# A change to a kernel

A Trainium2 kernel in raw Bass. Each change is traced through the code before it is run; then its result is given, and at the end why.

## The inputs

From the reference program:

~~~python
D_MODEL = 1024
BATCH = 1
SEQ = 256
DEPTH = 2
N_A_LAYERS = DEPTH // 2
N_B_LAYERS = DEPTH - N_A_LAYERS
N_DENSE_LAYERS = (DEPTH + 1) // 2
N_MOE_LAYERS = DEPTH // 2
HGRN_EXPAND = 128
HGRN_HEADS = D_MODEL // HGRN_EXPAND
HGRN_DK = HGRN_EXPAND
HGRN_DV = D_MODEL // HGRN_HEADS
HGRN_CHUNK = 64
SWA_HEAD_DIM = 64
SWA_Q_HEADS = D_MODEL // SWA_HEAD_DIM
SWA_KV_HEADS = 4
SWA_GROUP = SWA_Q_HEADS // SWA_KV_HEADS
WINDOW = 128
REL_BUCKETS = 32
REL_MAX_DIST = 128
D_FF_DENSE = 2816
N_EXPERTS = 8
TOP_K = 2
D_FF_EXPERT = 3584
MOE_BLOCK = 256
NORM_EPS = 1e-6
kernel_name = 'hybrid_hgrn2_swa_yoco_moe'
_drawn_inputs = setup_inputs
def setup_inputs(seed: int = 0) -> dict:
    key = jax.random.key(seed)
    ks = jax.random.split(key, 24)
    D = D_MODEL
    f32 = jnp.float32
    def w(k, shape, fan_in):
        return jax.random.normal(k, shape, f32) * (fan_in ** -0.5)
    def gain(k, shape):
        return 1.0 + 0.05 * jax.random.normal(k, shape, f32)
    q_width = SWA_Q_HEADS * SWA_HEAD_DIM
    kv_width = 2 * SWA_KV_HEADS * SWA_HEAD_DIM
    return {
        'x': jax.random.normal(ks[0], (BATCH, SEQ, D), f32),
        'hgrn_w_in': w(ks[1], (N_A_LAYERS, D, 4 * D), D),
        'hgrn_lb': 0.1 * jax.random.normal(ks[2], (DEPTH + 1, D), f32),
        'hgrn_gnorm': gain(ks[3], (N_A_LAYERS, HGRN_DV)),
        'hgrn_w_out': w(ks[4], (N_A_LAYERS, D, D), D),
        'swa_w_q': w(ks[5], (N_B_LAYERS, D, q_width), D),
        'swa_q_gain': gain(ks[6], (N_B_LAYERS, SWA_HEAD_DIM)),
        'swa_sink': jax.random.normal(ks[7], (N_B_LAYERS, SWA_Q_HEADS), f32),
        'swa_w_o': w(ks[8], (N_B_LAYERS, q_width, D), q_width),
        'kv_norm': gain(ks[9], (D,)),
        'kv_w': w(ks[10], (D, kv_width), D),
        'k_gain': gain(ks[11], (SWA_HEAD_DIM,)),
        'rel_bias': 0.5 * jax.random.normal(ks[12], (REL_BUCKETS, SWA_Q_HEADS), f32),
        'attn_norm': gain(ks[13], (DEPTH, D)),
        'ffn_norm': gain(ks[14], (DEPTH, D)),
        'ffn_w_gate': w(ks[15], (N_DENSE_LAYERS, D, D_FF_DENSE), D),
        'ffn_w_up': w(ks[16], (N_DENSE_LAYERS, D, D_FF_DENSE), D),
        'ffn_w_down': w(ks[17], (N_DENSE_LAYERS, D_FF_DENSE, D), D_FF_DENSE),
        'moe_router': w(ks[18], (N_MOE_LAYERS, D, N_EXPERTS), D),
        'moe_w_gate': w(ks[19], (N_MOE_LAYERS, N_EXPERTS, D, D_FF_EXPERT), D),
        'moe_w_up': w(ks[20], (N_MOE_LAYERS, N_EXPERTS, D, D_FF_EXPERT), D),
        'moe_w_down': w(ks[21], (N_MOE_LAYERS, N_EXPERTS, D_FF_EXPERT, D), D_FF_EXPERT),
    }
def setup_inputs(seed=0):
    import zlib
    import numpy as np
    out = dict(_drawn_inputs(seed))
    spreads = {}
    factors = {}
    for name, (base, spread) in spreads.items():
        noise = np.random.default_rng([zlib.crc32(name.encode()), seed]).standard_normal(out[name].shape)
        drawn = base * np.exp(spread * noise) if base else spread * noise
        out[name] = jnp.asarray(drawn.astype(out[name].dtype))
    for name, factor in factors.items():
        out[name] = (out[name] * factor).astype(out[name].dtype)
    return out
~~~

## The kernel

This version passes the check below. Parts that the changes do not touch are left out, as marked.

~~~python
import math
from contextlib import ExitStack
import numpy as np
import concourse.bass as bass
from concourse import mybir
P = 128
D = 1024
KT = D // P
T = 256
TT = T // P
HEADS, HD = 8, 128
CH = 64
NCH = T // CH
QH, KVH, AD = 16, 4, 64
GRP = QH // KVH
WIN = 128
BUCKETS, MAX_DIST = 32, 128
FF = 2816
E, FE = 8, 3584
FKT = FE // P
EPS = 1e-6
MASKED = -1e30
CW = 2048
RAW, SPLIT = 6, 3
LEAD = 2
N_IN, N_OUT, N_FF, N_DOWN, N_K, N_Q, N_V, N_O = 16, 4, 2 * FF // 256, FF // 256, 1, 4, 1, 4
C_OUT = N_IN
C_FF = C_OUT + N_OUT
C_DOWN = C_FF + N_FF
C_KV = C_DOWN + N_DOWN
C_Q = C_KV + N_K
C_V = C_Q + N_Q
C_O = C_V + N_V
C_MOE = C_O + N_O
CAP, GRPS, GTOK = 96, 3, 32
SUPERS = ((0, 512), (2048, 384))
N_UP, N_DN = 4 * KT, FE // 256
UP_RING, DN_RING = RAW + 2, 7
MAX_ITEMS = 13
ROWS = 1408
ZERO_ROW = ROWS - 1
K_ID, K_ANTI, K_TRI, K_STRICT, K_IOTA, K_HOT, K_MASK, K_END = 0, 128, 256, 640, 768, 896, 1280, 1664
K_ZERO, K_ALL = K_END, K_END + D
# ... lines 44 to 66 left out
def build_program(nc, a, out):
    f32, f32r = mybir.dt.float32, mybir.dt.float32r
    i32, u32 = mybir.dt.int32, mybir.dt.uint32
    ALU, ACT, AX = mybir.AluOpType, mybir.ActivationFunctionType, mybir.AxisListType
    MUL, ADD, SUB = ALU.mult, ALU.add, ALU.subtract
    def plain(ap):
        return ap.bitcast(f32)
# ... lines 74 to 77 left out
    for part in (1, 0, 2, 3):
# ... lines 79 to 84 left out
    for half in range(2):
# ... lines 86 to 89 left out
    def up_source(e, i):
        sup, half, kt = i // (2 * KT), i // KT % 2, i % KT
        at, n = SUPERS[sup]
        w = a["moe_w_up"] if half else a["moe_w_gate"]
        return w[0][bass.ds(e, 1), P * kt:P * kt + P, at:at + 4 * n].rearrange("e p c -> p (e c)")
    def down_source(e, i):
        r = 256 * i
        return a["moe_w_down"][0][bass.ds(e, 1), r:r + 256, :].rearrange("e (p k) c -> p (e k) c", k=2)
    scratch = nc.dram_tensor("bias_rows", [QH, 3 * P], f32, kind="Internal").ap()
    slot_rows = nc.dram_tensor("slot_rows", [ROWS, D], f32, kind="Internal").ap()
    x_rows = slot_rows.rearrange("r (q d) -> (r q) d", q=4)
    ctx = ExitStack()
    with ctx:
        def sb(stack, name, shape, dt=f32):
            return stack.enter_context(nc.sbuf_tensor(name, shape, dt))
        def sem(name):
            return ctx.enter_context(nc.semaphore(name))
        raw = sb(ctx, "raw", [P, RAW, CW])
        h = sb(ctx, "h", [P, TT, D])
        with ExitStack() as over:
            early = sb(over, "early", [P, TT, 2, D])
        ht_hi = sb(ctx, "ht_hi", [P, KT, T], f32r)
        ht_lo = sb(ctx, "ht_lo", [P, KT, T], f32r)
        xs = sb(ctx, "xs", [P, TT, D])
        const = sb(ctx, "const", [P, K_END])
        vecs = sb(ctx, "vecs", [64, P])
        cols = sb(ctx, "cols", [P, 64])
        gain_row = sb(ctx, "gain_row", [P, D])
        gnorm = sb(ctx, "gnorm", [P, HD])
        qgain = sb(ctx, "qgain", [P, AD])
        kgain = sb(ctx, "kgain", [P, AD])
        sink = sb(ctx, "sink", [P, QH])
        rel = sb(ctx, "rel", [BUCKETS, QH])
        router = sb(ctx, "router", [P, KT, E])
        bias_row = sb(ctx, "bias_row", [QH, 3 * P])
# ... lines 125 to 140 left out
        w_hi = sb(dense, "w_hi", [P, SPLIT, CW], f32r)
        w_lo = sb(dense, "w_lo", [P, SPLIT, CW], f32r)
# ... lines 143 to 146 left out
        eT = sb(s, "eT", [P, HEADS, T])
# ... lines 148 to 227 left out
        banks = [ctx.enter_context(nc.psum_tensor(f"bank{i}", [P, 512], f32)) for i in range(8)]
# ... lines 229 to 231 left out
        split_ready = sem("split_ready")
        chunk_used = sem("chunk_used")
# ... lines 234 to 242 left out
        turned = sem("turned")
        turn_hi = sem("turn_hi")
        turn_free = sem("turn_free")
# ... lines 246 to 255 left out
        part_done = sem("part_done")
        fresh_turned = sem("fresh_turned")
        fresh_hi = sem("fresh_hi")
        fresh_lo = sem("fresh_lo")
        row_full = sem("row_full")
        row_ready = sem("row_ready")
        gate_scaled = sem("gate_scaled")
        ident_loaded = sem("ident_loaded")
        vecs_loaded = sem("vecs_loaded")
        first_full = sem("first_full")
        first_hi = sem("first_hi")
        first_lo = sem("first_lo")
        keys_ready = sem("keys_ready")
        q_normed = sem("q_normed")
        f_ready = sem("f_ready")
        lb_logit = sem("lb_logit")
        lb_exp = sem("lb_exp")
        ln_ready = sem("ln_ready")
        rel_ready = sem("rel_ready")
# ... lines 275 to 332 left out
        def proj_bank(c):
            return banks[c % 4] if c < 12 else banks[4 + c % 2]
        def split_view(buf, c, width):
            return buf[:, c % SPLIT, :].rearrange("p (k c) -> p k c", c=width)
        def up_slot(i):
            k = i % UP_RING
            return raw[:, (C_MOE + k) % RAW, :] if k < RAW else up_more[:, k - RAW, :]
        LOGIT_BANKS = ([banks[2], banks[3], banks[0]], [banks[4], banks[5], banks[1]])
        OUT_BANKS = [[banks[2], banks[3]], [banks[0], banks[4]]]
        TURN_ATT = 2 + HEADS + 4 + TT + 4 + 4 * KVH
        GROUPS = ((0, 0), (0, 1), (1, 0), (1, 1))
        FRESH_1 = [banks[4], banks[5], banks[2], banks[3]]
        FRESH_2 = {(0, 0): banks[6], (0, 1): banks[7], (1, 0): banks[4], (1, 1): banks[5]}
        LO_FFN, LO_KV, LO_Q = 4, 8, 12
        END_BANKS = [banks[1], banks[2], banks[5], banks[0]]
        TURN0 = TURN_ATT + 4
        @block.sync
        def _(sp):
            for t in range(TT):
# ... lines 352 to 361 left out
            for c, src in enumerate(stream):
# ... lines 363 to 365 left out
                if c == C_FF + 4:
                    rows = a["moe_router"][0].rearrange("(q m c i) e -> q m i c e", m=4, c=4, i=GTOK)
                    for m in range(4):
                        part = router[GTOK * m:GTOK * m + GTOK, :, :].rearrange("p (c q) e -> p q c e", c=4)
                        for q in range(2):
                            sp.dma_start(part[:, q], rows[q, m]).then_inc(router_loaded, 16)
                if c >= RAW:
                    sp.wait_ge(split_ready, c - RAW + 1)
                dst = raw[:, c % RAW, :].rearrange("p (k c) -> p k c", k=src.shape[1])
                if c == 0:
                    sp.dma_start(dst[:, 0:4, :], src[:, 0:4, :]).then_inc(first_full, 16)
                    sp.dma_start(dst[:, 4:8, :], src[:, 4:8, :]).then_inc(raw_full[0], 16)
                else:
                    sp.dma_start(dst, src).then_inc(raw_full[c % RAW], 16)
            def load_up(e, i, used):
                if used is not None:
                    sp.wait_ge(up_used, used)
                    sp.sem_inc(sp_pace, 1)
                src = up_source(e, i)
                sp.dma_start(up_slot(i)[:, 0:src.shape[1]], src).then_inc(up_full[i % UP_RING], 16)
            def load_down(e, i, used):
                if used is not None:
                    sp.wait_ge(dn_used, used)
                    sp.sem_inc(sp_pace, 1)
                dst = dn[:, i % DN_RING, :].rearrange("p (k c) -> p k c", k=2)
                sp.dma_start(dst, down_source(e, i)).then_inc(dn_full[i % DN_RING], 16)
            for i in range(RAW):
                sp.wait_ge(split_ready, C_MOE - RAW + i + 1)
                load_up(0, i, None)
            sp.wait_ge(chunk_used, C_MOE)
            sp.wait_ge(h_part, 3 * 4)
            for i in range(RAW, UP_RING):
# ... lines 398 to 402 left out
            def load_rows(n):
                sp.dma_start(xr[:, :, :], x_rows[bass.ds(n * 4 * CAP, 4 * CAP), :].rearrange("(j p) d -> p j d", p=P)).then_inc(xr_loaded, 16)
# ... lines 405 to 430 left out
            def then(ins):
                own[0] += 1
                ins.then_inc(pool_own, 1)
                pool.wait_ge(pool_own, own[0])
            def inverse_root(i):
                pool.wait_ge(stats_ready, TT * i)
                mine = tok_rstd[:, i - 1, :]
                then(nc.gpsimd.tensor_scalar(mine, tok_sum[:, i - 1, :], 1.0 / D, EPS, MUL, ADD))
                nc.gpsimd.tensor_tensor(mine, mine, minus_half[:, :], ALU.pow).then_inc(rstd_ready, 1)
# ... lines 440 to 482 left out
        def _(act):
# ... lines 484 to 486 left out
            def then(ins):
                own[0] += 1
                ins.then_inc(act_own, 1)
                act.wait_ge(act_own, own[0])
            def round_chunk(c, slot_raw, raw_count, slot):
                act.wait_ge(raw_full[slot_raw], raw_count)
                if not (isinstance(c, int) and c < SPLIT):
                    act.wait_ge(chunk_used, c - (SPLIT - 1))
                nc.scalar.activation(w_hi[:, slot, :], raw[:, slot_raw, :], ACT.Copy).then_inc(hi_ready, 1)
            def round_to(c_last):
                while nxt[0] <= c_last:
                    c = nxt[0]
                    round_chunk(c, c % RAW, 16 * (c // RAW + 1), c % SPLIT)
                    nxt[0] += 1
            def head_roots(at, n, width, count):
                act.wait_ge(ssq_ready, count)
                nc.scalar.activation(rstd[:, at:at + n], ssq[:, at:at + n], ACT.Sqrt, bias=eps[:, :], scale=1.0 / width).then_inc(root_ready, 1)
            def norm_stats(i, tiles=range(TT)):
                for t in tiles:
                    if i:
                        act.wait_ge(h_part, 4 * (i - 1) + 2 * t + 2)
                    nc.scalar.activation(xs[:, t, :], h[:, t, :], ACT.Square, accum_out=tok_sum[:, i, t:t + 1]).then_inc(stats_ready, 1)
            def fresh_round(hi, gain_at, turned_at, group):
                t, half = group
                act.wait_ge(fresh_turned, turned_at + 2 * t + half + 1)
                for k in range(4):
                    kt = 4 * half + k
                    ins = nc.scalar.activation(hi[:, kt, P * t:P * t + P], FRESH_2[group][:, P * k:P * k + P], ACT.Copy,
                                               scale=cols[:, gain_at + kt:gain_at + kt + 1])
                ins.then_inc(fresh_hi, 1)
            def turn_split(hi):
                for u in range(4):
                    act.wait_ge(turned, ta[0] + 1)
                    bank = turn[ta[0] % 2]
                    nc.scalar.activation(hi[:, 2 * u:2 * u + 2, :], bank[:, :].rearrange("p (k t) -> p k t", k=2),
                                         ACT.Copy).then_inc(turn_hi, 1)
                    ta[0] += 1
            act.dma_start(const[:, 0:P], a["shape_constants"][:, 0:P]).then_inc(ident_loaded, 16)
            for dst, src in ((vecs[0:16, :], a["attn_norm"].rearrange("l (r c) -> (l r) c", c=P)),
                             (vecs[16:32, :], a["ffn_norm"].rearrange("l (r c) -> (l r) c", c=P)),
                             (vecs[32:40, :], a["kv_norm"].rearrange("(r c) -> r c", c=P)),
                             (vecs[40:64, :], a["hgrn_lb"].rearrange("l (r c) -> (l r) c", c=P))):
                act.dma_start(dst, src).then_inc(vecs_loaded, 16)
            act.dma_start(const[:, P:K_HOT], a["shape_constants"][:, P:K_HOT]).then_inc(consts_loaded, 16)
            act.wait_ge(eps_ready, 1)
            nc.scalar.activation(warm[:, :], eps[:, :], ACT.Square)
            act.wait_ge(x_loaded[0], 16)
            norm_stats(0, [0])
            def round_x(pairs):
                for u in pairs:
                    act.wait_ge(fresh_turned, u + 1)
                    for k in range(2):
                        kt = 2 * u + k
                        ins = nc.scalar.activation(ht_hi[:, kt, :], FRESH_1[u][:, T * k:T * k + T], ACT.Copy,
                                                   scale=cols[:, kt:kt + 1])
                    ins.then_inc(fresh_hi, 1)
            half_chunk = lambda buf, part: buf[:, 0, 1024 * part:1024 * part + 1024]
            act.wait_ge(turn_free, 1)
            round_x((0, 1))
            act.wait_ge(first_full, 16)
            nc.scalar.activation(half_chunk(w_hi, 0), half_chunk(raw, 0), ACT.Copy).then_inc(first_hi, 1)
            round_x((2, 3))
            act.wait_ge(raw_full[0], 16)
            nc.scalar.activation(half_chunk(w_hi, 1), half_chunk(raw, 1), ACT.Copy).then_inc(hi_ready, 1)
            nxt[0] = 1
            act.wait_ge(x_loaded[1], 16)
            norm_stats(0, [1])
            act.wait_ge(lb_logit, 1)
            nc.scalar.activation(lb[:, 0:3, :], lb[:, 0:3, :], ACT.Exp).then_inc(lb_exp, 1)
            round_to(LEAD - 1)
            ta[0] += 2
            flatT = lambda buf: buf[:, :, :].rearrange("p h t -> p (h t)")
            for c in range(N_IN):
                round_to(c + LEAD)
                if c >= 8:
                    act.wait_ge(chunk_used, c + 1)
                if c == 8:
                    act.wait_ge(rstd_ready, 1)
                if c == 3:
                    act.wait_ge(bias_made, 1)
                    act.dma_start(scratch, bias_row[:, :]).then_inc(bias_stored, 16)
                    blocks = ROWS // P
                    act.dma_start(slot_rows.rearrange("(n p) d -> p n d", p=P),
# ... lines 570 to 582 left out
                if c == 4:
                    act.wait_ge(f_ready, HEADS)
                    nc.scalar.activation(flatT(gT), flatT(fT), ACT.Ln).then_inc(ln_ready, 1)
                if c == 8:
                    act.wait_ge(rel_ready, 1)
                    nc.scalar.activation(flatT(eT), flatT(gT), ACT.Exp).then_inc(exp_ready, 1)
                if c == 10:
                    act.wait_ge(q_scaled, 1)
                    nc.scalar.activation(flatT(eT), flatT(gT), ACT.Exp, scale=-1.0).then_inc(expk_ready, 1)
                    act.wait_ge(decays, 1)
                    nc.scalar.activation(dec[:, :, :], dec[:, :, :], ACT.Exp).then_inc(dec_ready, 1)
# ... lines 594 to 642 left out
            def query_roots(half):
                for t in range(TT):
                    if t == 0:
                        act.wait_ge(tile_done, half + 1)
                    else:
                        act.wait_ge(chunk_used, C_Q + 2 * half + 2)
                    nc.scalar.activation(xs[:, t, 512 * half:512 * half + 512], banks[2 + 2 * half + t][:, :],
                                         ACT.Square, scale=tok_rstd[:, 2, t:t + 1]).then_inc(sq_ready, 1)
                head_roots(QH * half, QH, AD, 4 + 1 + TT * (half + 1))
# ... lines 652 to 657 left out
            def att_round(g):
                use = ta[0] + 4 * g + 3
                act.wait_ge(turned, use + 1)
                nc.scalar.activation(ht_hi[:, 2 * g:2 * g + 2, :],
                                     turn[use % 2][:, :].rearrange("p (k t) -> p k t", k=2), ACT.Copy).then_inc(turn_hi, 1)
# ... lines 663 to 712 left out
        def _(dve):
# ... lines 714 to 716 left out
            def then(ins):
                own[0] += 1
                ins.then_inc(dve_own, 1)
                dve.wait_ge(dve_own, own[0])
            def rest_chunk(c, slot_raw, slot):
                dve.wait_ge(hi_ready, c + 1)
                nc.vector.tensor_tensor(w_lo[:, slot, :], raw[:, slot_raw, :], plain(w_hi[:, slot, :]), SUB).then_inc(split_ready, 1)
            def rest_to(c_last):
                while nxt[0] <= c_last:
                    c = nxt[0]
                    rest_chunk(c, c % RAW, c % SPLIT)
                    nxt[0] += 1
            def fresh_rest(hi, lo, gain_at, lo_at, group):
                t, half = group
                dve.wait_ge(fresh_hi, lo_at + 2 * t + half + 1)
                for k in range(4):
                    kt = 4 * half + k
                    ins = nc.vector.scalar_tensor_tensor(
                        out=lo[:, kt, P * t:P * t + P], in0=FRESH_2[group][:, P * k:P * k + P],
                        scalar=cols[:, gain_at + kt:gain_at + kt + 1], in1=plain(hi[:, kt, P * t:P * t + P]), op0=MUL, op1=SUB)
                ins.then_inc(fresh_lo, 1)
            def copy_row(i):
                dve.wait_ge(row_full, i + 1)
                nc.vector.tensor_copy(rstd_row[:, :], banks[5][:, 0:T]).then_inc(row_ready, 1)
            def turn_rest(hi, lo):
                for u in range(4):
                    dve.wait_ge(turn_hi, rounded[0] + 1)
                    bank = turn[td[0] % 2]
                    nc.vector.tensor_tensor(lo[:, 2 * u:2 * u + 2, :], bank[:, :].rearrange("p (k t) -> p k t", k=2),
                                            plain(hi[:, 2 * u:2 * u + 2, :]), SUB).then_inc(turn_free, 1)
                    td[0] += 1
                    rounded[0] += 1
            def turn_copy(dst, part=None):
                dve.wait_ge(turned, td[0] + 1)
                src = turn[td[0] % 2][:, :] if part is None else turn[td[0] % 2][:, 0:part]
                if len(dst.shape) == 3:
                    src = src.rearrange("p (a b) -> p a b", a=dst.shape[1])
                nc.vector.tensor_copy(dst, src).then_inc(turn_free, 1)
                td[0] += 1
            def add_part(c, done, group, bank, scale):
                t, half = group
                if group == (1, 1):
                    dve.wait_ge(chunk_used, c + 1)
                else:
                    dve.wait_ge(part_done, done + 2 * t + half + 1)
                part = h[:, t, 512 * half:512 * half + 512]
                if scale is None:
                    nc.vector.tensor_tensor(part, part, bank[:, :], ADD).then_inc(h_part, 1)
                else:
                    nc.vector.scalar_tensor_tensor(out=part, in0=bank[:, :], scalar=scale, in1=part, op0=MUL, op1=ADD).then_inc(h_part, 1)
            rounded = [0]
            nc.vector.memset(eps[:, :], EPS).then_inc(eps_ready, 1)
            turn_copy(cols[:, :], 64)
            dve.wait_ge(turn_free, 1)
            def rest_x(pairs):
                for u in pairs:
                    dve.wait_ge(fresh_hi, u + 1)
                    for k in range(2):
                        kt = 2 * u + k
                        ins = nc.vector.scalar_tensor_tensor(
                            out=ht_lo[:, kt, :], in0=FRESH_1[u][:, T * k:T * k + T], scalar=cols[:, kt:kt + 1],
                            in1=plain(ht_hi[:, kt, :]), op0=MUL, op1=SUB)
                    ins.then_inc(fresh_lo, 1)
            half_chunk = lambda buf, part: buf[:, 0, 1024 * part:1024 * part + 1024]
            rest_x((0, 1))
            dve.wait_ge(first_hi, 1)
            nc.vector.tensor_tensor(half_chunk(w_lo, 0), half_chunk(raw, 0), plain(half_chunk(w_hi, 0)), SUB).then_inc(first_lo, 1)
            rest_x((2, 3))
            dve.wait_ge(hi_ready, 1)
            nc.vector.tensor_tensor(half_chunk(w_lo, 1), half_chunk(raw, 1), plain(half_chunk(w_hi, 1)), SUB).then_inc(split_ready, 1)
            nxt[0] = 1
            l = [cols[:, 40 + 8 * i:48 + 8 * i] for i in range(3)]
            then(nc.vector.tensor_tensor(lb[:, 3, :], l[0], l[1], ALU.max))
            then(nc.vector.tensor_tensor(lb[:, 3, :], lb[:, 3, :], l[2], ALU.max))
            nc.vector.tensor_tensor(lb[:, 0:3, :], cols[:, 40:64].rearrange("p (l k) -> p l k", l=3),
                                    lb[:, 3:4, :].to_broadcast([P, 3, 8]), SUB).then_inc(lb_logit, 1)
            dve.wait_ge(lb_exp, 1)
            then(nc.vector.tensor_tensor(lb[:, 4, :], lb[:, 0, :], lb[:, 1, :], ADD))
            then(nc.vector.tensor_tensor(lb[:, 4, :], lb[:, 4, :], lb[:, 2, :], ADD))
            then(nc.vector.reciprocal(lb[:, 5, :], lb[:, 4, :]))
            then(nc.vector.tensor_tensor(lb[:, 6, :], lb[:, 0, :], lb[:, 5, :], MUL))
            then(nc.vector.tensor_scalar(lb[:, 7, :], lb[:, 6, :], -1.0, 1.0, MUL, ADD))
            rest_to(LEAD - 1)
            def chunks(buf):
                return buf[:, :, :].rearrange("p h (c s) -> p h c s", s=CH)
            def mask_scores(hd):
                dve.wait_ge(turned, td[0] + 1)
                if hd >= 2:
                    dve.wait_ge(o_done, hd - 1)
                nc.vector.tensor_tensor(sc[:, hd % 2, :], turn[td[0] % 2][:, 0:3 * P], const[:, K_TRI:K_TRI + 3 * P],
                                        MUL).then_inc(turn_free, 1)
                td[0] += 1
            flatT = lambda buf: buf[:, :, :].rearrange("p h t -> p (h t)")
            def scale_features(c):
                dst = fT if c < 4 else qT
                i = c % 4
                dve.wait_ge(chunk_used, c + 1)
                nc.vector.tensor_tensor(dst[:, 2 * i:2 * i + 2, :], proj_bank(c)[:, :].rearrange("p (k t) -> p k t", k=2),
                                        rstd_row[:, :].unsqueeze(1).to_broadcast([P, 2, T]), MUL).then_inc(feat_free, 1)
            for c in range(N_IN):
# ... lines 817 to 822 left out
                if c == 2:
                    dve.wait_ge(turned, td[0] + 1)
                    nc.vector.tensor_tensor(bias_row[:, :], turn[td[0] % 2][0:QH, 0:3 * P], const[0:QH, K_MASK:K_MASK + 3 * P],
                                            ADD).then_inc(bias_made, 1)
                    dve.wait_ge(bias_made, 1)
                    then(nc.vector.tensor_scalar(qgain[:, :], qgain[:, :], AD ** -0.5, None, MUL))
                    nc.vector.tensor_tensor(kgain[:, :], kgain[:, :], qgain[:, :], MUL).then_inc(turn_free, 1)
                    td[0] += 1
                if c < 4:
# ... lines 832 to 877 left out
            def head_sums(n):
                b = 2 * (n % 2) + n // 2
                dve.wait_ge(sq_ready, n + 1)
                nc.vector.tensor_reduce(ssq[:, 4 * n:4 * n + 4],
                                        eT[:, 2 * b:2 * b + 2, :].rearrange("p h t -> p (h t)").rearrange("p (n e) -> p n e", e=HD),
                                        AX.X, ADD).then_inc(ssq_ready, 1)
# ... lines 884 to 971 left out
            def query_sums(half):
                for t in range(TT):
                    dve.wait_ge(sq_ready, 4 + TT * half + t + 1)
                    at = QH * half + 8 * t
                    nc.vector.tensor_reduce(ssq[:, at:at + 8], heads(xs[:, t, 512 * half:512 * half + 512]), AX.X, ADD).then_inc(ssq_ready, 1)
            def query_norms(half):
                dve.wait_ge(root_ready, 4 + half)
                both = rstd[:, QH * half:QH * half + QH]
                then(nc.vector.reciprocal(both, both))
                for t in range(TT):
                    at = QH * half + 8 * t
                    part = rstd[:, at:at + 8]
                    then(nc.vector.tensor_scalar(part, part, tok_rstd[:, 2, t:t + 1], None, MUL))
                    nc.vector.tensor_tensor(heads(xs[:, t, 512 * half:512 * half + 512]), heads(banks[2 + 2 * half + t][:, :]),
                                            part.unsqueeze(2).to_broadcast([P, 8, AD]), MUL).then_inc(q_normed, 1)
# ... lines 987 to 1002 left out
            def largest(g):
                l = LOGIT_BANKS[g % 2]
                dve.wait_ge(logits_full, 3 * g + 1)
                then(nc.vector.reduce_max(mx[:, g, 0, :], l[0][:, :].rearrange("p (h k) -> p h k", h=4), axis=AX.X))
                for i in range(2):
                    dve.wait_ge(logits_full, 3 * g + 2 + i)
                    then(nc.vector.reduce_max(mx[:, g, 1, 2 * i:2 * i + 2], l[1 + i][:, :].rearrange("p (h k) -> p h k", h=2), axis=AX.X))
                snk = sink[:, GRP * g:GRP * g + GRP].unsqueeze(1).to_broadcast([P, TT, GRP])
                then(nc.vector.tensor_tensor(mx[:, g, :, :], mx[:, g, :, :], snk, ALU.max))
                nc.vector.tensor_tensor(sinkd[:, g, :, :], snk, mx[:, g, :, :], SUB)
                nc.vector.tensor_scalar(negm[:, g, :, :], mx[:, g, :, :], -1.0, None, MUL).then_inc(negm_ready, 1)
            def normalise(g):
                pr = prs[g % 2]
                dve.wait_ge(exps_ready, g + 1)
                then(nc.vector.tensor_tensor(rsum[:, g, :, :], rsum[:, g, :, :], sinkd[:, g, :, :], ADD))
                then(nc.vector.reciprocal(rsum[:, g, :, :], rsum[:, g, :, :]))
                nc.vector.tensor_tensor(pr[:, 0:4, :], pr[:, 0:4, :], rsum[:, g, 0, :].unsqueeze(2).to_broadcast([P, 4, P]),
                                        MUL).then_inc(probs_ready, 1)
                p1 = pr[:, 4:12, :].rearrange("p (h k) c -> p h (k c)", k=2)
                nc.vector.tensor_tensor(p1, p1, rsum[:, g, 1, :].unsqueeze(2).to_broadcast([P, 4, 2 * P]), MUL).then_inc(probs_ready, 1)
            def att_rest(g):
                dve.wait_ge(turn_hi, rounded[0] + 1)
                nc.vector.tensor_tensor(ht_lo[:, 2 * g:2 * g + 2, :], turn[td[0] % 2][:, :].rearrange("p (k t) -> p k t", k=2),
                                        plain(ht_hi[:, 2 * g:2 * g + 2, :]), SUB).then_inc(turn_free, 1)
                rounded[0] += 1
                td[0] += 1
# ... lines 1029 to 1163 left out
            for t in range(TT):
                for half in range(2):
                    part = h[:, t, 512 * half:512 * half + 512]
                    dve.wait_ge(end_full, 2 * t + half + 1)
                    nc.vector.tensor_tensor(part, part, END_BANKS[2 * t + half][:, :], ADD).then_inc(combined, 1)
        @block.tensor
        def _(pe):
            tp = [0]
            ident = const[:, K_ID:K_ID + P]
            def product(dst, st, mv, first, last):
                nc.tensor.matmul(dst, st[0], mv[0], start=first, stop=False)
                nc.tensor.matmul(dst, st[0], mv[1], start=False, stop=False)
                return nc.tensor.matmul(dst, st[1], mv[0], start=False, stop=last)
            def turn_bank():
                if tp[0] >= 2:
                    pe.wait_ge(turn_free, tp[0] - 1)
                bank = turn[tp[0] % 2]
                tp[0] += 1
                return bank
            def turn_rows(rows, quarters=range(4)):
                for u in quarters:
                    bank = turn_bank()
                    for k in range(2):
                        for t in range(TT):
                            kt = 2 * u + k
                            ins = nc.tensor.transpose(bank[:, 256 * k + P * t:256 * k + P * t + P],
                                                      rows(t)[:, P * kt:P * kt + P], ident)
                    ins.then_inc(turned, 1)
            def turn_fresh(t, half, at):
                pe.wait_ge(h_part, at + 2 * t + half + 1)
                bank = FRESH_2[(t, half)]
                for k in range(4):
                    kt = 4 * half + k
                    ins = nc.tensor.transpose(bank[:, P * k:P * k + P], h[:, t, P * kt:P * kt + P], ident)
                ins.then_inc(fresh_turned, 1)
            def spread_row(i):
                pe.wait_ge(rstd_ready, i + 1)
                for t in range(TT):
                    ins = nc.tensor.matmul(banks[5][:, P * t:P * t + P], tok_rstd[:, i, t:t + 1].to_broadcast([P, P]), ident,
                                           start=True, stop=True)
                ins.then_inc(row_full, 1)
            def split_since(since, kt):
                if since is not None and kt % 2 == 0:
                    pe.wait_ge(turn_free, since + kt // 2 + 1)
            def to_features(c, bank, hi, lo, fresh=None):
                if c > 0:
                    pe.wait_ge(split_ready, c + 1)
                wh, wl = split_view(w_hi, c, 256), split_view(w_lo, c, 256)
                for half in range(2):
                    for k in range(KT):
                        if half == 0 and fresh is not None and k in fresh:
                            pe.wait_ge(fresh_lo, fresh[k])
                        if c == half == 0 and k in (0, 4):
                            if k == 0:
                                pe.wait_ge(first_lo, 1)
                            else:
                                pe.wait_ge(split_ready, 1)
                        cut = slice(P * half, P * half + P)
                        ins = product(bank[:, 256 * half:256 * half + 256], (wh[:, k, cut], wl[:, k, cut]),
                                      (hi[:, k, :], lo[:, k, :]), k == 0, k == KT - 1)
                ins.then_inc(chunk_used, 1)
            def to_rows(c, width, kts, k0, n_k, hi, lo, dst, since=None, tell=False, fresh=None, then_turn=None):
                pe.wait_ge(split_ready, c + 1)
                wh, wl = split_view(w_hi, c, width), split_view(w_lo, c, width)
                for t in range(TT):
                    for q in range(max(1, width // 512)):
                        w = min(width, 512)
                        for k in range(kts):
                            kt = k0 + k
                            if t == q == 0:
                                split_since(since, kt)
                            if fresh is not None and q == 0 and (t, k) in fresh:
                                pe.wait_ge(fresh_lo, fresh[t, k])
                            tok = slice(P * t, P * t + P)
                            cut = slice(w * q, w * q + w)
                            ins = product(dst(t, q), (hi[:, kt, tok], lo[:, kt, tok]), (wh[:, k, cut], wl[:, k, cut]),
                                          kt == 0, kt == n_k - 1)
                        if k0 + kts == n_k and tell == "parts" and (t, q) != (1, 1):
                            ins.then_inc(part_done, 1)
                        if then_turn is not None and (t, q) == (1, 0):
                            turn_fresh(0, 0, then_turn)
                            turn_fresh(0, 1, then_turn)
                    if t == 0 and tell == "tile" and k0 + kts == n_k:
                        ins.then_inc(tile_done, 1)
                ins.then_inc(chunk_used, 1)
                if then_turn is not None:
                    turn_fresh(1, 0, then_turn)
                    turn_fresh(1, 1, then_turn)
            pe.wait_ge(ident_loaded, 16)
            pe.wait_ge(vecs_loaded, 16 * 4)
            nc.tensor.transpose(turn_bank()[:, 0:64], vecs[:, :], const[0:64, K_ID:K_ID + 64]).then_inc(turned, 1)
            for t in range(TT):
                pe.wait_ge(x_loaded[t], 16)
                for kt in range(KT):
                    u, k = divmod(kt, 2)
                    ins = nc.tensor.transpose(FRESH_1[u][:, T * k + P * t:T * k + P * t + P], h[:, t, P * kt:P * kt + P], ident)
                    if t == 1 and k == 1:
                        ins.then_inc(fresh_turned, 1)
            def project(c):
                if 4 <= c < 12:
                    pe.wait_ge(feat_free, c - 3)
                if c == 12 or c == 13:
                    pe.wait_ge(row_ready, 1)
                if c >= 14:
                    pe.wait_ge(proj_free, c - 9)
                bank = proj_bank(c)
                if c < 8:
                    to_features(c, bank, ht_hi, ht_lo, {k: k // 2 + 1 for k in range(0, KT, 2)} if c == 0 else None)
                else:
                    to_rows(c, 256, KT, 0, KT, ht_hi, ht_lo, lambda t, q: bank[:, 256 * t:256 * t + 256])
            for c in range(14):
                project(c)
                if c == 0:
                    spread_row(0)
                if c == 1:
                    pe.wait_ge(consts_loaded, 16)
                    pe.wait_ge(params_loaded, 16 * 7)
                    nc.tensor.matmul(turn_bank()[0:QH, 0:3 * P], rel[:, :], const[0:BUCKETS, K_HOT:K_HOT + 3 * P],
                                     start=True, stop=True).then_inc(turned, 1)
            pe.wait_ge(hgrn_ready, 1)
            def scores(hd):
                bank = turn_bank()
                score_use.append(tp[0])
                key = lambda j: fT[:, hd, CH * j:CH * j + CH]
# ... lines 1288 to 1295 left out
                whole(0, P + CH, CH, key(2), later(2, 3, 1))
                whole(CH, P, P, key(3), qT[:, hd, P:T]).then_inc(turned, 1)
            def readout(hd):
                pe.wait_ge(turn_free, score_use[hd])
                at = HD * (hd % 4)
                d0 = banks[hd // 4][:, at:at + HD]
                d1 = banks[2 + hd // 4][:, at:at + HD]
                s_ = sc[:, hd % 2, :]
                v0, v1 = (val[:, t, HD * hd:HD * hd + HD] for t in range(2))
                nc.tensor.matmul(d0, s_[:, 0:P], v0, start=True, stop=True)
                nc.tensor.matmul(d1, s_[:, 2 * P:3 * P], v0, start=True, stop=False)
                nc.tensor.matmul(d1, s_[:, P:2 * P], v1, start=False, stop=True).then_inc(o_done, 1)
            score_use = []
            scores(0)
# ... lines 1310 to 1341 left out
            def biases(g, b):
                t, first, last = logit_banks[b]
                nc.tensor.matmul(LOGIT_BANKS[g % 2][b][:, :], const[:, K_ANTI:K_ANTI + P],
                                 bias_rev[:, GRP * g + first:GRP * g + last, 2 * P - P * (t + 1):2 * P],
                                 start=True, stop=False)
            two_tiles = lambda bank: lambda t, q: bank[:, 256 * t:256 * t + 256]
            def queries(i):
                half, part = divmod(i, 2)
                to_rows(C_Q + i, 512, 4, 4 * part, KT, ht_hi, ht_lo, lambda t, q: banks[2 + 2 * half + t][:, :], None, "tile",
                        fresh={(t, 0): LO_Q + 2 * t + part + 1 for t in range(TT)} if half == 0 else None)
            queries_turned = []
            def turn_queries(half):
                for t in range(TT):
                    pe.wait_ge(q_normed, TT * half + t + 1)
                    bank = turn_bank()
                    for k in range(4):
                        ins = nc.tensor.transpose(bank[:, P * k:P * k + P], xs[:, t, P * (4 * half + k):P * (4 * half + k) + P], ident)
                    ins.then_inc(turned, 1)
                queries_turned.append(tp[0])
# ... lines 1361 to 1388 left out
            def turn_probs(g):
                for u in range(3):
                    bank = turn_bank()
                    pe.wait_ge(probs_ready, 2 * g + (1 if u == 0 else 2))
                    for k in range(4):
                        ins = nc.tensor.transpose(bank[:, P * k:P * k + P], prs[g % 2][:, 4 * u + k, :], ident)
                    ins.then_inc(turned, 1)
                return tp[0]
            def attend(g, turned_by):
                pT = pTs[g % 2]
                pe.wait_ge(turn_free, turned_by)
                bank = turn_bank()
                for hh in range(GRP):
                    row, at = AD * (hh % 2), 256 * (hh // 2)
                    v = [vt[:, t, AD * g:AD * g + AD] for t in range(TT)]
                    d = bank[row:row + AD, at:at + 2 * P]
                    nc.tensor.matmul(d[:, 0:P], v[0], pT[:, hh, :], start=True, stop=True)
                    nc.tensor.matmul(d[:, P:2 * P], v[0], pT[:, 4 + 2 * hh, :], start=True, stop=False)
                    ins = nc.tensor.matmul(d[:, P:2 * P], v[1], pT[:, 5 + 2 * hh, :], start=False, stop=True)
                ins.then_inc(turned, 1)
# ... lines 1409 to 1414 left out
            def project_out(i):
                pe.wait_ge(turn_free, attended[i])
                to_rows(C_O + i, D, 2, 2 * i, KT, ht_hi, ht_lo, lambda t, q: OUT_BANKS[t][q][:, :], None, "parts")
# ... lines 1418 to 1457 left out
            def gather(j):
                for t in range(TT):
                    for c in range(4):
                        ins = nc.tensor.matmul(banks[GRPS + j][GTOK * c:GTOK * c + GTOK, 0:256], sel[:, t, GTOK * j:GTOK * j + GTOK],
                                               xs[:, t, 256 * c:256 * c + 256], start=t == 0, stop=t == TT - 1)
                ins.then_inc(gathered, 1)
            def up_products(out_banks, i, w):
                kt = i % KT
                chunk = up_slot(i)[:, 0:4 * w].rearrange("p (m c i) -> p c m i", c=4, i=2 * GTOK)
                for j in range(GRPS):
                    for c in range(4):
                        ins = nc.tensor.matmul(out_banks[j][GTOK * c:GTOK * c + GTOK, 0:w], xT[:, j, kt, :],
                                               chunk[:, c], start=kt == 0, stop=kt == KT - 1)
                ins.then_inc(up_used, 1)
# ... lines 1472 to 1519 left out
_INS = ["x", "hgrn_w_in", "hgrn_lb", "hgrn_gnorm", "hgrn_w_out", "swa_w_q", "swa_q_gain", "swa_sink", "swa_w_o",
        "kv_norm", "kv_w", "k_gain", "rel_bias", "attn_norm", "ffn_norm", "ffn_w_gate", "ffn_w_up", "ffn_w_down",
        "moe_router", "moe_w_gate", "moe_w_up", "moe_w_down"]
def kernel(**inputs):
    import concourse.bacc as bacc
    from concourse.bass_utils import run_bass_kernel_spmd
    nc = bacc.Bacc("TRN2", target_bir_lowering=False, num_devices=1)
    arrays = {name: np.ascontiguousarray(inputs[name]) for name in _INS}
    arrays["shape_constants"] = shape_constants()
    aps = {name: nc.dram_tensor(f"in_{name}", v.shape, mybir.dt.from_np(v.dtype), kind="ExternalInput").ap()
           for name, v in arrays.items()}
    out = nc.dram_tensor("out", (1, T, D), mybir.dt.float32, kind="ExternalOutput").ap()
    build_program(nc, aps, out)
    r = run_bass_kernel_spmd(nc, [{f"in_{k}": v for k, v in arrays.items()}], core_ids=[0])
    return r.results[0]["out"]
~~~

## The check

Each version is built for the chip and then run in the instruction-level simulator with its race detector on. The run must end, and the outputs must be finite and agree with the reference within bounds. A version can fail by a data race, a semaphore race, a deadlock, NaN or inf, wrong values, a read of memory that it has not written, or a refusal by the build. The simulator fills memory that was never written with NaN and refuses most reads of bytes that still belong to an earlier tile.

## Change 1, to the kernel above

~~~diff
--- before.py
+++ after.py
@@ -112,7 +112,7 @@
         ht_lo = sb(ctx, "ht_lo", [P, KT, T], f32r)
         xs = sb(ctx, "xs", [P, TT, D])
         const = sb(ctx, "const", [P, K_END])
-        vecs = sb(ctx, "vecs", [64, P])
+        vecs = sb(ctx, "vecs", [96, P])
         cols = sb(ctx, "cols", [P, 64])
         gain_row = sb(ctx, "gain_row", [P, D])
         gnorm = sb(ctx, "gnorm", [P, HD])
@@ -262,6 +262,8 @@
         gate_scaled = sem("gate_scaled")
         ident_loaded = sem("ident_loaded")
         vecs_loaded = sem("vecs_loaded")
+        gain_loaded = sem("gain_loaded")
+        blank_ready = sem("blank_ready")
         first_full = sem("first_full")
         first_hi = sem("first_hi")
         first_lo = sem("first_lo")
@@ -339,7 +341,7 @@
             return raw[:, (C_MOE + k) % RAW, :] if k < RAW else up_more[:, k - RAW, :]
         LOGIT_BANKS = ([banks[2], banks[3], banks[0]], [banks[4], banks[5], banks[1]])
         OUT_BANKS = [[banks[2], banks[3]], [banks[0], banks[4]]]
-        TURN_ATT = 2 + HEADS + 4 + TT + 4 + 4 * KVH
+        TURN_ATT = 3 + HEADS + 4 + TT + 4 + 4 * KVH
         GROUPS = ((0, 0), (0, 1), (1, 0), (1, 1))
         FRESH_1 = [banks[4], banks[5], banks[2], banks[3]]
         FRESH_2 = {(0, 0): banks[6], (0, 1): banks[7], (1, 0): banks[4], (1, 1): banks[5]}
@@ -521,11 +523,11 @@
                     nc.scalar.activation(hi[:, 2 * u:2 * u + 2, :], bank[:, :].rearrange("p (k t) -> p k t", k=2),
                                          ACT.Copy).then_inc(turn_hi, 1)
                     ta[0] += 1
+            act.dma_start(vecs[0:16, :], a["attn_norm"].rearrange("l (r c) -> (l r) c", c=P)).then_inc(gain_loaded, 16)
             act.dma_start(const[:, 0:P], a["shape_constants"][:, 0:P]).then_inc(ident_loaded, 16)
-            for dst, src in ((vecs[0:16, :], a["attn_norm"].rearrange("l (r c) -> (l r) c", c=P)),
-                             (vecs[16:32, :], a["ffn_norm"].rearrange("l (r c) -> (l r) c", c=P)),
-                             (vecs[32:40, :], a["kv_norm"].rearrange("(r c) -> r c", c=P)),
-                             (vecs[40:64, :], a["hgrn_lb"].rearrange("l (r c) -> (l r) c", c=P))):
+            for dst, src in ((vecs[32:48, :], a["ffn_norm"].rearrange("l (r c) -> (l r) c", c=P)),
+                             (vecs[48:56, :], a["kv_norm"].rearrange("(r c) -> r c", c=P)),
+                             (vecs[56:80, :], a["hgrn_lb"].rearrange("l (r c) -> (l r) c", c=P))):
                 act.dma_start(dst, src).then_inc(vecs_loaded, 16)
             act.dma_start(const[:, P:K_HOT], a["shape_constants"][:, P:K_HOT]).then_inc(consts_loaded, 16)
             act.wait_ge(eps_ready, 1)
@@ -549,12 +551,12 @@
             act.wait_ge(raw_full[0], 16)
             nc.scalar.activation(half_chunk(w_hi, 1), half_chunk(raw, 1), ACT.Copy).then_inc(hi_ready, 1)
             nxt[0] = 1
+            round_to(LEAD - 1)
             act.wait_ge(x_loaded[1], 16)
             norm_stats(0, [1])
             act.wait_ge(lb_logit, 1)
             nc.scalar.activation(lb[:, 0:3, :], lb[:, 0:3, :], ACT.Exp).then_inc(lb_exp, 1)
-            round_to(LEAD - 1)
-            ta[0] += 2
+            ta[0] += 3
             flatT = lambda buf: buf[:, :, :].rearrange("p h t -> p (h t)")
             for c in range(N_IN):
                 round_to(c + LEAD)
@@ -765,8 +767,9 @@
                 else:
                     nc.vector.scalar_tensor_tensor(out=part, in0=bank[:, :], scalar=scale, in1=part, op0=MUL, op1=ADD).then_inc(h_part, 1)
             rounded = [0]
+            nc.vector.memset(eT[:, 0, 0:P], 0.0).then_inc(blank_ready, 1)
             nc.vector.memset(eps[:, :], EPS).then_inc(eps_ready, 1)
-            turn_copy(cols[:, :], 64)
+            turn_copy(cols[:, 0:16], 16)
             dve.wait_ge(turn_free, 1)
             def rest_x(pairs):
                 for u in pairs:
@@ -785,6 +788,9 @@
             dve.wait_ge(hi_ready, 1)
             nc.vector.tensor_tensor(half_chunk(w_lo, 1), half_chunk(raw, 1), plain(half_chunk(w_hi, 1)), SUB).then_inc(split_ready, 1)
             nxt[0] = 1
+            rest_to(LEAD - 1)
+            turn_copy(cols[:, 16:64], 48)
+            dve.wait_ge(turn_free, 2)
             l = [cols[:, 40 + 8 * i:48 + 8 * i] for i in range(3)]
             then(nc.vector.tensor_tensor(lb[:, 3, :], l[0], l[1], ALU.max))
             then(nc.vector.tensor_tensor(lb[:, 3, :], lb[:, 3, :], l[2], ALU.max))
@@ -796,7 +802,6 @@
             then(nc.vector.reciprocal(lb[:, 5, :], lb[:, 4, :]))
             then(nc.vector.tensor_tensor(lb[:, 6, :], lb[:, 0, :], lb[:, 5, :], MUL))
             then(nc.vector.tensor_scalar(lb[:, 7, :], lb[:, 6, :], -1.0, 1.0, MUL, ADD))
-            rest_to(LEAD - 1)
             def chunks(buf):
                 return buf[:, :, :].rearrange("p h (c s) -> p h c s", s=CH)
             def mask_scores(hd):
@@ -1206,18 +1211,12 @@
                 if since is not None and kt % 2 == 0:
                     pe.wait_ge(turn_free, since + kt // 2 + 1)
             def to_features(c, bank, hi, lo, fresh=None):
-                if c > 0:
-                    pe.wait_ge(split_ready, c + 1)
+                pe.wait_ge(split_ready, c + 1)
                 wh, wl = split_view(w_hi, c, 256), split_view(w_lo, c, 256)
                 for half in range(2):
                     for k in range(KT):
                         if half == 0 and fresh is not None and k in fresh:
                             pe.wait_ge(fresh_lo, fresh[k])
-                        if c == half == 0 and k in (0, 4):
-                            if k == 0:
-                                pe.wait_ge(first_lo, 1)
-                            else:
-                                pe.wait_ge(split_ready, 1)
                         cut = slice(P * half, P * half + P)
                         ins = product(bank[:, 256 * half:256 * half + 256], (wh[:, k, cut], wl[:, k, cut]),
                                       (hi[:, k, :], lo[:, k, :]), k == 0, k == KT - 1)
@@ -1249,9 +1248,12 @@
                 if then_turn is not None:
                     turn_fresh(1, 0, then_turn)
                     turn_fresh(1, 1, then_turn)
+            pe.wait_ge(blank_ready, 1)
+            for _ in range(10):
+                nc.tensor.matmul(banks[0][:, 0:P], eT[:, 0, 0:P], eT[:, 0, 0:P], start=True, stop=True)
             pe.wait_ge(ident_loaded, 16)
-            pe.wait_ge(vecs_loaded, 16 * 4)
-            nc.tensor.transpose(turn_bank()[:, 0:64], vecs[:, :], const[0:64, K_ID:K_ID + 64]).then_inc(turned, 1)
+            pe.wait_ge(gain_loaded, 16)
+            nc.tensor.transpose(turn_bank()[:, 0:16], vecs[0:16, :], const[0:16, K_ID:K_ID + 16]).then_inc(turned, 1)
             for t in range(TT):
                 pe.wait_ge(x_loaded[t], 16)
                 for kt in range(KT):
@@ -1259,6 +1261,24 @@
                     ins = nc.tensor.transpose(FRESH_1[u][:, T * k + P * t:T * k + P * t + P], h[:, t, P * kt:P * kt + P], ident)
                     if t == 1 and k == 1:
                         ins.then_inc(fresh_turned, 1)
+            pe.wait_ge(vecs_loaded, 16 * 3)
+            nc.tensor.transpose(turn_bank()[:, 0:48], vecs[32:80, :], const[32:80, K_ID + 32:K_ID + 80]).then_inc(turned, 1)
+            def first_features(bank):
+                wh, wl = split_view(w_hi, 0, 256), split_view(w_lo, 0, 256)
+                for part in range(2):
+                    if part:
+                        pe.wait_ge(split_ready, 1)
+                    else:
+                        pe.wait_ge(first_lo, 1)
+                    for half in range(2):
+                        cut, dst = slice(P * half, P * half + P), bank[:, 256 * half:256 * half + 256]
+                        for k in range(4 * part, 4 * part + 4):
+                            if half == 0 and k % 2 == 0:
+                                pe.wait_ge(fresh_lo, k // 2 + 1)
+                            nc.tensor.matmul(dst, wh[:, k, cut], ht_hi[:, k, :], start=k == half == 0, stop=False, skip_group_check=True)
+                            nc.tensor.matmul(dst, wh[:, k, cut], ht_lo[:, k, :], start=False, stop=False, skip_group_check=True)
+                            ins = nc.tensor.matmul(dst, wl[:, k, cut], ht_hi[:, k, :], start=False, stop=k == KT - 1, skip_group_check=True)
+                ins.then_inc(chunk_used, 1)
             def project(c):
                 if 4 <= c < 12:
                     pe.wait_ge(feat_free, c - 3)
@@ -1267,15 +1287,16 @@
                 if c >= 14:
                     pe.wait_ge(proj_free, c - 9)
                 bank = proj_bank(c)
-                if c < 8:
-                    to_features(c, bank, ht_hi, ht_lo, {k: k // 2 + 1 for k in range(0, KT, 2)} if c == 0 else None)
+                if c == 0:
+                    first_features(bank)
+                elif c < 8:
+                    to_features(c, bank, ht_hi, ht_lo)
                 else:
                     to_rows(c, 256, KT, 0, KT, ht_hi, ht_lo, lambda t, q: bank[:, 256 * t:256 * t + 256])
             for c in range(14):
                 project(c)
-                if c == 0:
+                if c == 1:
                     spread_row(0)
-                if c == 1:
                     pe.wait_ge(consts_loaded, 16)
                     pe.wait_ge(params_loaded, 16 * 7)
                     nc.tensor.matmul(turn_bank()[0:QH, 0:3 * P], rel[:, :], const[0:BUCKETS, K_HOT:K_HOT + 3 * P],
~~~

### Trace

1. Hunks in order.
 - `vecs` grows from 64 to 96 partitions.
 - New semaphores `gain_loaded` and `blank_ready`.
 - `TURN_ATT` starts at 3 instead of 2.
 - ACT: the attn_norm load goes first, on `gain_loaded`; three other loads land at rows 32:48, 48:56 and 56:80.
 - ACT: `round_to(LEAD - 1)` moves before `norm_stats(0, [1])`; `ta[0] += 3`.
 - DVE: a memset of `eT[:, 0, 0:P]`; the copy into `cols` splits into 16 and 48 columns; `rest_to(LEAD - 1)` moves earlier.
 - PE `to_features`: the c == 0 waits go.
 - PE: ten warm-up matmuls into banks[0], a 16-row transpose, then a 48-row transpose after the x transposes.
 - PE: `first_features` replaces chunk 0; `spread_row(0)` moves from after c = 0 to after c = 1.

2. Warm-up. Who writes `eT[:, 0, 0:P]`? The DVE memset, with `blank_ready` on it; PE waits `blank_ready, 1`. All 128 partitions and 128 columns are covered, so no NaN is read. Both operands are f32. The output is banks[0], 128 columns, start and stop set. The next printed writer of banks[0] is `first_features`, also PE, and the Trainium skill's TensorE page says matmuls complete in program order.

3. Can ACT's later `Exp` into eT overtake the warm-up reads? At c == 8 ACT first executes `act.wait_ge(chunk_used, c + 1)`, value 9, which PE raises long after the warm-up. It is ordered. The stack lines that place eT are partly left out, so an alias cannot be judged.

4. Vectors. Rows 0:16 are read after `gain_loaded` 16, which one DMA raises. Rows 32:80 are read after `vecs_loaded` 48: three DMAs of 16 each, so the full total proves all landed. Rows 16:32 and 80:96 are never written; the transposes read 0:16 and 32:80 only. The identity block `const[32:80, K_ID + 32:K_ID + 80]` is the diagonal block of the same partitions, a 48x48 identity, under `ident_loaded`.

5. Is a PE operand on partitions 32 to 79 legal? Data and identity both start at 32, so they agree. The Trainium skill's TensorE page allows operand starts at 0/32/64/96 and describes row_grp as a four-bit mask of 32-row strips; 48 rows from 32 lie in strips 1 and 2, ending at 79, below the 96 allocated. The description of tiling as 32x32 or 64x64 leaves doubt, because a 64-row tile at 32 is not on a 64 boundary. No printed line or page forbids the operand. This stays the main open risk, of kind H.

6. Column contents. Output columns 0:48 hold ffn 0:16, kv 16:24 and lb 24:48. Copied to `cols[:, 16:64]`, they land at 16:32, 32:40 and 40:64, so `cols[:, 40 + 8 * i:...]` still names lb. `turn_copy(cols[:, 0:16], 16)` supplies the attn gains that `round_x` reads after `turn_free, 1`. For the second copy, `dve.wait_ge(turn_free, 2)` precedes the lb maxima.

7. Turn counts. Use 0 is the gains in turn[0], use 1 the vectors in turn[1], use 2 the bias in turn[0]. PE at use 2 waits `turn_free, tp[0] - 1` = 1, so the gains were copied. DVE at c == 2 has td = 2, waits turned 3, and reads turn[0]. This matches. ACT's `ta` becomes 3, and TURN_ATT rises by 1. `mask_scores` and `readout` use td and tp, which carry the extra use themselves. Parity flips later, but the printed readers index by `% 2` of their counters.

8. Does the reordered start deadlock? ACT finishes chunk 0, then `round_chunk(1)`: it waits raw_full[1] at 16, has no chunk_used wait since 1 < SPLIT, and raises hi_ready to 2. DVE `rest_to(1)` takes that and raises split_ready to 2. DVE then waits turned 2, which PE raises after x_loaded and vecs_loaded, both unconditional DMAs. lb_logit follows, and ACT waits for it after `norm_stats(0, [1])`. No cycle.

9. `spread_row(0)` after c = 1. Project(1) needs split_ready 2, raised before DVE enters the chunk loop. `rstd_ready` needs stats_ready 2, from ACT's norm_stats before its lb wait, and Pool's pow. So DVE's `copy_row(0)`, whose call is left out, can be met if it sits in the loop; PE first needs feat_free at c = 4. ACT and DVE need `chunk_used` 1 for chunk 3, which project(0) gives. No cycle appears.

10. Bank 5 written by `spread_row(0)` was FRESH_1[1], read by ACT and DVE. PE waited fresh_lo up to 4 inside `first_features`; fresh_lo 2 already follows DVE's reads of bank 5, and DVE had waited for ACT's fresh_hi. Banks 2 and 3, taken by project(2) and project(3), close through fresh_lo 4.

11. `first_features` sums. Trip part 0, half 0, k = 0: `start=k == half == 0` is true, so the bank's bits clear on four quadrants, and columns 0:256 are overwritten. Half 1, k = 0: start is False, bits of columns 256:512 are clear, so it overwrites, then accumulates. Part 1, k = 4 to 7 adds in both halves, with no further start. Each half gets 8 x 3 products; stop comes at k = 7. `skip_group_check=True` is on each of the interleaved groups. The warm-up bits are cleared by that one start.

12. Chunk 0 waits. Part 0 uses w slots 0:1024, i.e. k 0 to 3, after first_lo 1, which follows first_hi. Part 1 waits split_ready 1. fresh_lo 1 to 4 are waited at k = 0, 2, 4, 6 in half 0; half 1 reads the same features later. DVE raises fresh_lo 1 and 2, then first_lo, then 3 and 4, then split_ready: no mutual wait. The last matmul raises chunk_used once, as its readers expect.

13. Removed waits in `to_features`: only c == 0 needed them, and chunks 1 to 7 keep `split_ready, c + 1`. Space grows little: vecs is still 512 bytes per partition.

14. Weighing. Ordering, counts, column mapping and written bits all close on printed lines. The riskiest new access is the transpose of `vecs[32:80, :]`; `vecs_loaded, 16 * 3` closes its data, and a start at partition 32 is on the permitted list, though its 48-row span keeps a build refusal possible. The forecast is a pass, with H as the leading alternative.

Verdict before the run: it passes the check (chance of passing: 62 in 100).

### Result

The version was refused by the build.

~~~text
AssertionError: Matmult input 0 (const) accesses 48 partitions starting at partition 32; an SBUF/PSUM operand of a non-DMA instruction must start at partition 0 (up to 128 partitions), 64 (up to 64) or 32 or 96 (up to 32)
  line 1553, in kernel: build_program(nc, aps, out)
  line 1174, in build_program: @block.tensor
  line 1265, in _: nc.tensor.transpose(turn_bank()[:, 0:48], vecs[32:80, :], const[32:80, K_ID + 32:K_ID + 80]).then_inc(turned, 1)
~~~

## Trying a fix

Step 5 of the trace already found this fault as its open risk. The message names input 0 (const): `const[32:80, K_ID + 32:K_ID + 80]` takes 48 partitions from 32, where at most 32 are allowed; `vecs[32:80, :]` shares the span. Start 64 allows 64.

~~~diff
--- before.py
+++ after.py
@@ -113,5 +113,5 @@
         xs = sb(ctx, "xs", [P, TT, D])
         const = sb(ctx, "const", [P, K_END])
-        vecs = sb(ctx, "vecs", [96, P])
+        vecs = sb(ctx, "vecs", [112, P])
         cols = sb(ctx, "cols", [P, 64])
         gain_row = sb(ctx, "gain_row", [P, D])
@@ -526,7 +526,7 @@
             act.dma_start(vecs[0:16, :], a["attn_norm"].rearrange("l (r c) -> (l r) c", c=P)).then_inc(gain_loaded, 16)
             act.dma_start(const[:, 0:P], a["shape_constants"][:, 0:P]).then_inc(ident_loaded, 16)
-            for dst, src in ((vecs[32:48, :], a["ffn_norm"].rearrange("l (r c) -> (l r) c", c=P)),
-                             (vecs[48:56, :], a["kv_norm"].rearrange("(r c) -> r c", c=P)),
-                             (vecs[56:80, :], a["hgrn_lb"].rearrange("l (r c) -> (l r) c", c=P))):
+            for dst, src in ((vecs[64:80, :], a["ffn_norm"].rearrange("l (r c) -> (l r) c", c=P)),
+                             (vecs[80:88, :], a["kv_norm"].rearrange("(r c) -> r c", c=P)),
+                             (vecs[88:112, :], a["hgrn_lb"].rearrange("l (r c) -> (l r) c", c=P))):
                 act.dma_start(dst, src).then_inc(vecs_loaded, 16)
             act.dma_start(const[:, P:K_HOT], a["shape_constants"][:, P:K_HOT]).then_inc(consts_loaded, 16)
@@ -1263,5 +1263,5 @@
                         ins.then_inc(fresh_turned, 1)
             pe.wait_ge(vecs_loaded, 16 * 3)
-            nc.tensor.transpose(turn_bank()[:, 0:48], vecs[32:80, :], const[32:80, K_ID + 32:K_ID + 80]).then_inc(turned, 1)
+            nc.tensor.transpose(turn_bank()[:, 0:48], vecs[64:112, :], const[64:112, K_ID + 64:K_ID + 112]).then_inc(turned, 1)
             def first_features(bank):
                 wh, wl = split_view(w_hi, 0, 256), split_view(w_lo, 0, 256)
~~~

Both transpose inputs now span partitions 64 to 111, within the 64 allowed from 64. The three loads fill all 48 rows in the same order, so `cols[:, 16:64]` keeps its contents, and `ident_loaded` covers the identity block. `vecs` keeps 512 bytes per partition. What remains is a fault that the refusal hid, in the interleaved groups, the moved `spread_row(0)` or a left-out alias of `eT`. A pass is likely. Chance of passing: 82 in 100.

The patched version passed the check.

The pass confirms that both operands of the second transpose are accepted at start 64 with 48 partitions, and that the faults the forecast feared behind the refusal did not show. It was not run on a chip. The patch cures the fault and adds no wait. The warm-up, the split vector loads and `first_features` all stay. It only declares `vecs` with 16 more partitions, and rows 16:64 are left unused.

## Why change 1 failed

The deciding rule is the build's own: the start partition of a non-DMA operand bounds how many partitions it may take, so a listed start is not enough. Before the change, `vecs[:, :]` with `const[0:64, K_ID:K_ID + 64]` began at partition 0, where any count up to 128 is accepted. Splitting off the attn_norm gains moved the other three vectors to a nonzero start and so brought the span limit into play.

On a chip. The build refuses this version, so no program exists and nothing reaches a chip.

The trace in hindsight. Step 5 went wrong. It took up the right operands and asked the right question, then took the start at 32 as sufficient and inferred from the row strips that strips 1 and 2 could be joined. The list 0/32/64/96 gives starts, not spans. The step even noted that a 64-row tile at 32 is off a 64 boundary. Followed through, that doubt points to the refusal. Step 14 then kept the refusal only as the leading alternative. It also said that the ordering closes on printed lines, though step 3 had left an alias of `eT` unjudged and step 9 rested on the left-out call of `copy_row(0)`.

Step 4 called the identity block sound for data, which holds but says nothing of legality. The patched version bears out the column mapping of step 6, since its output columns keep the same order.

The forecast was a pass; the result is a refusal by the build, the kind that the trace calls H.

To carry over. When a change moves or widens an SBUF or PSUM operand of any non-DMA instruction, check its start and its partition count together: by the message, 0 allows up to 128 partitions, 64 allows up to 64, and 32 or 96 allows up to 32.
